# A change to a kernel

A Trainium2 kernel in raw Bass. Each change is traced through the code before it is run; then its result is given, and at the end why.

## The inputs

From the reference program:

~~~python
D_MODEL = 1024
BATCH = 1
SEQ = 512
DEPTH = 1
D_CONV = D_MODEL
CONV_A_WIDTH = 31
D_RNN = 1536
N_RNN_HEADS = 16
RNN_HEAD_DIM = D_RNN // N_RNN_HEADS
CONV_B_WIDTH = 4
LRU_C = 8.0
D_FF = 4 * D_MODEL
EPS = 1e-6
SPLITS = (D_CONV, D_CONV, D_RNN, D_RNN, D_MODEL, D_MODEL)
D_IN = sum(SPLITS)
DEPTH_2 = 2
N_A_LAYERS = DEPTH_2 // 2
N_B_LAYERS = DEPTH_2 - N_A_LAYERS
HGRN_EXPAND = 128
HGRN_HEADS = D_MODEL // HGRN_EXPAND
HGRN_DK = HGRN_EXPAND
HGRN_DV = D_MODEL // HGRN_HEADS
HGRN_CHUNK = 64
MLA_HEADS = 16
MLA_NOPE = 128
MLA_ROPE = 64
MLA_V = 128
MLA_Q_LORA = 256
MLA_KV_LORA = 256
ROPE_THETA = 10000.0
QBLOCK = 128
D_FF_2 = 4 * D_MODEL
_drawn_inputs = setup_inputs
def setup_inputs(seed=0):
    out = dict(first_inputs(seed))
    for name, value in second_inputs(seed + 1).items():
        if name != "x":
            out[name + "_2"] = value
    return out
def setup_inputs(seed=0):
    import zlib
    import numpy as np
    out = dict(_drawn_inputs(seed))
    spreads = {}
    factors = {'g_mix': 4.281,
     'conv_a_b': 2.858,
     'ln_g': 5.279,
     'ln_b': 6.024,
     'b_rg_a': 8.0,
     'b_rg_x': 8.0,
     'g_mlp': 2.754,
     'hgrn_norm_2': 3.411,
     'hgrn_g_norm_2': 4.615,
     'mla_norm_2': 8.0,
     'mla_q_norm_2': 8.0,
     'kv_in_norm_2': 8.0,
     'kv_norm_2': 8.0,
     'final_norm_2': 8.806,
     'mlp_norm_2': 3.877}
    for name, (base, spread) in spreads.items():
        noise = np.random.default_rng([zlib.crc32(name.encode()), seed]).standard_normal(out[name].shape)
        drawn = base * np.exp(spread * noise) if base else spread * noise
        out[name] = __import__('jax').numpy.asarray(drawn.astype(out[name].dtype))
    for name, factor in factors.items():
        out[name] = (out[name] * factor).astype(out[name].dtype)
    return out
~~~

## The kernel

This version passes the check below. Parts that the changes do not touch are left out, as marked.

~~~python
from contextlib import ExitStack
import numpy as np
import concourse.bass as bass
from concourse import mybir
P = 128
T = 512
TB = T // P
D = 1024
KD = D // P
D_RNN = 1536
RT = D_RNN // P
TAPS_A = 31
TAPS_B = 4
HEADS_H = 8
HEADS_M = 16
NOPE, ROPE = 128, 64
# ... lines 17 to 30 left out
VECTOR_WIDTHS = [
    ("g_mix", 8), ("b_in", 56), ("conv_a_b", 8), ("ln_g", 8), ("ln_b", 8), ("conv_b_b", 12),
# ... lines 33 to 35 left out
    ("conv_b_w", 48), ("conv_a_w", 248), ("eps", 1),
# ... lines 37 to 43 left out
CHUNKS = [("ug", 8), ("xb", 6), ("sb", 4), ("gb", 6), ("sa", 4), ("bandya", 8), ("bo", 8), ("wo", 4),
# ... lines 45 to 54 left out
def build_program(nc, a, out):
    ctx = ExitStack()
    with ctx:
# ... lines 58 to 73 left out
        tmp, a_tmp = place("tmp", [P, 4, T], F32)
        rst, a_rst = place("rst", [P, 2, T], F32)
        X, _ = place("X", [P, KD, T], F32)
        XH, a_xh = place("XH", [P, KD, T], F32R)
        XL, _ = place("XL", [P, KD, T], F32R)
        S = top[0]
        TILE = T * 4
        x_tm, _ = place("x_tm", [P, TB, D], F32, S)
        CO, _ = place("CO", [P, KD, T], F32, S)
        LR, _ = place("LR", [P, 6, T], F32, S)
        MH, _ = place("MH", [P, KD, T], F32R, S)
        V, _ = place("V", [P, RT, T], F32, S + 8 * TILE)
        VGH, _ = place("VGH", [P, RT, T], F32R, S + 8 * TILE)
        G, _ = place("G", [P, RT, T], F32, S + 20 * TILE)
        VGL, _ = place("VGL", [P, RT, T], F32R, S + 20 * TILE)
        XBR_MORE = RT * 4 * 4
        XBR, _ = place("XBR", [P, RT, 4 + T], F32, S + 20 * TILE)
        SBG, _ = place("SBG", [P, KD, T], F32, S + 32 * TILE + XBR_MORE)
        ML, _ = place("ML", [P, KD, T], F32R, S + 32 * TILE + XBR_MORE)
        GA, _ = place("GA", [P, KD, T], F32, S + 40 * TILE + XBR_MORE)
        M, _ = place("M", [P, KD, T], F32, S + 40 * TILE + XBR_MORE)
        PAD = TAPS_A - 1
        UP, _ = place("UP", [P, 2, PAD + T], F32, a_tmp + 2 * TILE)
        VH, _ = place("VH", [P, 3, T], F32R, a_tmp)
        VL, _ = place("VL", [P, 3, T], F32R, a_tmp + 3 * TILE)
        assert a_rst == a_tmp + 4 * TILE
        at_end = S + 48 * TILE + XBR_MORE
        FH, _ = place("FH", [P, KD, T], F32R, S)
        FL, _ = place("FL", [P, KD, T], F32R, S + KD * TILE)
        base = S
        OH, _ = place("OH", [P, KD, T], F32R, base)
        OL, _ = place("OL", [P, KD, T], F32R, base + 8 * TILE)
# ... lines 106 to 120 left out
        AH, _ = place("AH", [P, HEADS_M, T], F32R, a_xh)
        AL, _ = place("AL", [P, HEADS_M, T], F32R, S)
        base = S + 16 * TILE
        KN, _ = place("KN", [P, 4, T], F32, base)
        QN, _ = place("QN", [P, 4, T], F32, base + 4 * TILE)
        VT, _ = place("VT", [P, TB, 512], F32, base + 8 * TILE)
        TRIANGLE = TB * (TB + 1) // 2 * P
        PM, _ = place("PM", [P, 2, TRIANGLE], F32, base + 12 * TILE)
        PT, _ = place("PT", [P, TRIANGLE], F32, base + 17 * TILE)
        QR, _ = place("QR", [P, 4, T], F32, base + 20 * TILE)
        KR, _ = place("KR", [P, T], F32, base + 24 * TILE)
# ... lines 132 to 135 left out
        CKH, _ = place("CKH", [P, 2, T], F32R, base + 28 * TILE)
        CKL, _ = place("CKL", [P, 2, T], F32R, base + 30 * TILE)
        CQH, _ = place("CQH", [P, 2, T], F32R, a_tmp)
        CQL, _ = place("CQL", [P, 2, T], F32R, a_tmp + 2 * TILE)
        CQ, _ = place("CQ", [P, 8, T], F32, S + 8 * TILE)
        CK, _ = place("CK", [P, 8, T], F32, S)
# ... lines 142 to 146 left out
        ps = ctx.enter_context(nc.psum_tensor("ps", [P, 8, T], F32))
# ... lines 148 to 159 left out
        def s_(name):
            if name not in S_:
                S_[name] = sem(name)
            return S_[name]
        taken_over = {
            "a_exp": ("lru_b", RT), "a_mask": ("lru_e", RT), "a_max": ("lru_iv", RT), "a_nmax": ("lru_m", RT),
            "a_pm": ("lru_m1", RT), "a_pt": ("lru_r", RT), "a_ptc": ("lru_s", RT), "a_pv": ("lru_t", RT),
            "a_qk": ("lru_x", RT), "a_rs": ("vg_hi", RT), "ah_done": ("vg_t", RT), "al_done": ("vh_done", RT),
            "kn_done": ("vl_done", RT), "qn_done": ("gb_zz", RT), "qr_a": ("gb_p", RT),
            "qr_done": ("gb_th", RT), "qr_raw": ("gb_g", RT), "qr_swap": ("u_done", KD),
# ... lines 170 to 181 left out
        def signals(n, what):
# ... lines 183 to 186 left out
            if kind_of[n] == "scaled":
                if what in ("hi", "lo"):
                    return KD
                return 0 if n in ("n_hg", "n_mla") else {"sq": KD, "add": KD - 1, "mean": 1, "ln": 1, "inv": 1}[what]
# ... lines 191 to 200 left out
        def col(name, k=0, n=1):
            return vec[:, COLUMN[name] + k:COLUMN[name] + k + n]
        def dcol(name, k):
            return vec[:, bass.ds(k + COLUMN[name], 1)]
# ... lines 205 to 223 left out
        def inverse_act(act, n, width, dst=None):
            act.activation(rst[:, 0], ps[:, 7], ACT.Ln, bias=col("eps"), scale=1.0 / width).then_inc(sig(n, "ln"), 1)
            act.wait_ge(*at(n, "ln", 1))
            act.activation(rst[:, 1] if dst is None else dst, rst[:, 0], ACT.Exp, scale=-0.5)\
                .then_inc(sig(n, "inv"), 1)
        def norm_act(act, n, ready, split=True, first=None):
            for k in range(KD):
# ... lines 231 to 233 left out
                act.activation(tmp[:, k % 4], X[:, k], ACT.Square).then_inc(sig(n, "sq"), 1)
# ... lines 235 to 238 left out
            if split:
                for k in range(KD):
                    act.wait_ge(*at(n, "t", k + 1))
                    act.activation(XH[:, k], tmp[:, 2 + k % 2], ACT.Copy).then_inc(sig(n, "hi"), 1)
        def norm_pe(pe, n):
            for k in range(KD):
                pe.wait_ge(*at(n, "sq", k + 1))
                pe.matmul(ps[:, 7], ones[:], tmp[:, k % 4], start=k == 0, stop=k == KD - 1)\
                    .then_inc(sig(n, "mean"), 1)
        def norm_dve(dve, n, gain, off=0, split=True, invert=True):
            if invert:
                dve.wait_ge(*at(n, "inv", 1))
            for k in range(KD + 1):
                if k < KD:
                    if split and k >= 2:
                        dve.wait_ge(*at(n, "lo", k - 1))
                    dve.scalar_tensor_tensor(tmp[:, 2 + k % 2] if split else X[:, k], X[:, k],
                                             col(gain, off + k), rst[:, 1], ALU.mult, ALU.mult)\
                        .then_inc(sig(n, "t"), 1)
                if split and k >= 1:
                    dve.wait_ge(*at(n, "hi", k))
                    dve.tensor_tensor(XL[:, k - 1], tmp[:, 2 + (k - 1) % 2], XH[:, k - 1].bitcast(F32),
                                      ALU.subtract).then_inc(sig(n, "lo"), 1)
        def scaled_act(act, n, ready, gain, off=0, xh=XH, split=None):
            for k in range(KD):
# ... lines 264 to 266 left out
                act.activation(xh[:, k], X[:, k], ACT.Copy, scale=col(gain, off + k)).then_inc(sig(n, "hi"), 1)
        def squares_act(act, n, inverse=True):
            for k in range(KD):
                if k >= 4:
                    act.wait_ge(*at(n, "add", k - 4 + (k == 4)))
                act.activation(tmp[:, k % 4], X[:, k], ACT.Square).then_inc(sig(n, "sq"), 1)
# ... lines 273 to 277 left out
        def scaled_dve(dve, n, gain, off=0, xh=XH, xl=XL):
            for k in range(KD):
                dve.wait_ge(*at(n, "hi", k + 1))
                dve.scalar_tensor_tensor(xl[:, k], X[:, k], col(gain, off + k), xh[:, k].bitcast(F32), ALU.mult,
                                         ALU.subtract).then_inc(sig(n, "lo"), 1)
        def squares_dve(dve, n, inverse=True):
            for k in range(1, KD):
                dve.wait_ge(*at(n, "sq", k + 1))
                if k >= 2:
                    dve.wait_ge(*at(n, "add", k - 1))
                dve.tensor_tensor(rst[:, 0], rst[:, 0] if k >= 2 else tmp[:, 0], tmp[:, k % 4], ALU.add)\
                    .then_inc(sig(n, "add"), 1)
            if inverse:
                dve.wait_ge(*at(n, "inv", 1))
        def squares_pe(pe, n):
            pe.wait_ge(*at(n, "add", KD - 1))
# ... lines 294 to 296 left out
        def _(sp):
# ... lines 298 to 305 left out
            def load8(c, s, w, col0, row0=0, waited=False):
# ... lines 307 to 309 left out
                for h in range(2):
                    sp.dma_start(v[:, 4 * h:4 * h + 4],
                                 w[bass.ds(row0 + 512 * h, 512), bass.ds(col0, 256)]
                                 .rearrange("(k p) n -> p k n", p=P)).then_inc(raw_in[s], 16)
            def load1(c, s, w, col0, kt):
                slot_free(c)
                v = raw[:, s, 0:kt * P].rearrange("p (k n) -> p k n", k=kt)
                for h in range(2):
                    sp.dma_start(v[:, h * kt // 2:(h + 1) * kt // 2],
                                 w[h * kt * P // 2:(h + 1) * kt * P // 2, bass.ds(col0, P)]
# ... lines 320 to 332 left out
            load_pairs("gb", 3, 2 * D + D_RNN)
            load_pairs("sa", 2, 2 * D + 2 * D_RNN)
            c = FIRST["bandya"]
            with sp.Fori(0, 4) as i:
# ... lines 337 to 339 left out
                for gate, w in enumerate((a["w_rg_a"], a["w_rg_x"])):
                    for j in range(4):
                        r = 96 * j
                        while r < 96 * j + 96:
                            r1 = min(96 * j + 96, (r // P + 1) * P)
                            q = 96 * j
                            while q < 96 * j + 96:
                                q1 = min(96 * j + 96, (q // P + 1) * P)
                                b = 7 * gate + BAND.index((r // P, q // P))
                                sp.dma_start(
                                    raw[r % P:r % P + r1 - r, 0, b * P + q % P:b * P + q % P + q1 - q],
                                    w[bass.ds(i * 4 + j, 1), r - 96 * j:r1 - 96 * j,
# ... lines 352 to 362 left out
            with sp.Fori(0, 4) as i:
                for s in range(2):
                    load1(2 * i + c + s, s, a["w_b_out"], i * 256 + P * s, RT)
# ... lines 366 to 379 left out
            with sp.Fori(0, HEADS_H) as h:
                for s, ws in enumerate((("hgrn_w_q_2", "hgrn_w_f_2"), ("hgrn_w_g_2", "hgrn_w_i_2"))):
# ... lines 382 to 384 left out
                    for n, w in enumerate(ws):
                        sp.dma_start(v[:, :, n * P:(n + 1) * P],
                                     a[w][:, bass.ds(h * P, P)].rearrange("(k p) n -> p k n", p=P)).then_inc(raw_in[s], 16)
# ... lines 388 to 403 left out
            with sp.Fori(0, 4) as i:
                slot_free(2 * i + c)
                src = a["mla_w_uq_2"].rearrange("(k p) (h n) -> k p h n", p=P, n=NOPE + ROPE)
                for k in range(2):
                    sp.dma_start(raw[:, 0, k * 512:(k + 1) * 512].rearrange("p (h n) -> p h n", h=4),
                                 src[k][:, bass.ds(i * 4, 4), 0:NOPE]).then_inc(parts_in, 16)
                    sp.dma_start(raw[:, 0, 1024 + k * 256:1280 + k * 256].rearrange("p (h n) -> p h n", h=4),
                                 src[k][:, bass.ds(i * 4, 4), NOPE:NOPE + ROPE]).then_inc(parts_in, 16)
# ... lines 412 to 415 left out
                for h, w in enumerate(("kv_w_uk_2", "kv_w_uv_2")):
                    sp.dma_start(raw[:, 1, h * 1024:(h + 1) * 1024].rearrange("p (k n) -> p k n", k=2),
                                 a[w][:, bass.ds(i * 512, 512)].rearrange("(k p) n -> p k n", p=P))\
# ... lines 419 to 423 left out
            load_mlp(FIRST["mlp2"], a["mlp_w_up_2"][1], a["mlp_w_down_2"][1])
            for s in range(2):
                load8(N_CHUNKS + s, s, a["mlp_w_down_2"][1], 512 + 256 * s, 3 * Q_FF)
            for b, (ready, n) in enumerate((("y_act", 3), ("y_dve", 3), ("y_act", 4), ("y_dve", 4))):
                sp.wait_ge(s_(ready), n)
                sp.dma_start(out[0, b * P:(b + 1) * P], y_tm[:, b]).then_inc(out_done, 16)
            sp.wait_ge(out_done, 16 * TB)
        @block.gpsimd
        def _(pool):
            pool.sem_inc(lo_done, 2)
            def split_lo(c, s):
                pool.wait_ge(hi_done, c + 1)
                pool.tensor_tensor(w_lo[:, s], raw[:, s], w_hi[:, s].bitcast(F32), ALU.subtract)\
                    .then_inc(lo_done, 1)
            with pool.Fori(0, FIRST["bandya"] // 2 - 1) as i:
                for s in range(2):
                    split_lo(2 * i + s, s)
            split_lo(FIRST["bandya"] - 2, 0)
            pool.wait_ge(lo_done, 2 + FIRST["bandya"] - 1)
            pool.memset(raw[:, 0], 0.0).then_inc(band_zero, 1)
            split_lo(FIRST["bandya"] - 1, 1)
            with pool.Fori(FIRST["bandya"] // 2, N_CHUNKS // 2) as i:
                for s in range(2):
                    split_lo(2 * i + s, s)
        @block.scalar
        def _(act):
            def split_hi(c, s):
                act.wait_ge(raw_in[s], 16 * (c - s) + 32)
                act.wait_ge(halves, 2 * c + 2)
                act.activation(w_hi[:, s], raw[:, s], ACT.Copy).then_inc(hi_done, 1)
            for k in range(KD):
                act.wait_ge(s_("x_turned"), k + 1)
                act.activation(X[:, k], ps[:, k % 4], ACT.Copy).then_inc(s_("x_fm"), 1)
            act.wait_ge(consts_in, 32)
            act.sem_inc(s_("z_evac"), 4)
            norm_act(act, "n_mix", lambda k: (s_("x_fm"), k + 1), first=lambda: (split_hi(0, 0), split_hi(1, 1)))
            act.wait_ge(s_("lam_abs"), 2)
            act.activation(small[:, 24:36], small[:, 12:24], ACT.Exp, scale=-1.0).then_inc(s_("lam_e"), 1)
            ev = s_("z_evac")
            def four_columns(stage, i, dst, func, bias, off=0):
                c = FIRST[stage]
                for j in range(4):
                    act.wait_ge(halves, half_at(2 * i + c + j // 2, j % 2))
                    act.activation(dst[:, bass.ds(4 * i + j, 1), off:off + T], ps[:, j:j + 1], func,
                                   bias=dcol("b_in", 4 * i + bias + j)).then_inc(ev, 1)
                    if j % 2:
                        split_hi(2 * i + c + j // 2 + 2, j // 2)
            def columns(stage, iters, dst, func, bias, off=0):
                with act.Fori(0, iters) as i:
                    four_columns(stage, i, dst, func, bias, off)
            c = FIRST["ug"]
            with act.Fori(0, 4) as i:
                for j in range(4):
                    act.wait_ge(halves, half_at(2 * i + c + j // 2, j % 2))
                    act.activation((CO, GA)[j // 2][:, bass.ds(2 * i + j % 2, 1)], ps[:, j:j + 1],
                                   (ACT.Identity, ACT.Sigmoid)[j // 2],
                                   bias=dcol("b_in", 2 * i + KD * (j // 2) + j % 2)).then_inc(ev, 1)
                    if j % 2:
                        split_hi(2 * i + c + j // 2 + 2, j // 2)
            columns("xb", 3, XBR, ACT.Identity, 2 * KD, 4)
            columns("sb", 2, SBG, ACT.Sigmoid, 48)
            act.wait_ge(s_("v_done"), RT)
            def gelu_act(g):
                for j in range(3):
                    if g:
                        act.wait_ge(s_("gb_g"), 3 * g - 2 + j)
                    act.wait_ge(ev, 4 + 36 + 3 * g + j + 1)
                    act.activation(ps[:, 4 + j], G[:, 3 * g + j], ACT.Square).then_inc(s_("gb_zz"), 1)
                for j in range(3):
# ... lines 493 to 503 stand in the diff
                act.wait_ge(s_("xc_done"), k + 1)
                if k >= 4:
                    act.wait_ge(s_("xc_add"), max(k - 4, 1))
                act.activation(tmp[:, k % 4], CO[:, k], ACT.Square).then_inc(s_("xc_sq"), 1)
            c = FIRST["sa"]
            act.wait_ge(s_("u_done"), KD)
            for i in range(2):
                for j in range(4):
                    act.wait_ge(halves, half_at(2 * i + c + j // 2, j % 2))
                    act.activation(M[:, 4 * i + j], ps[:, j], ACT.Sigmoid, bias=col("b_in", 40 + 4 * i + j))\
                        .then_inc(ev, 1)
# ... lines 515 to 520 stand in the diff
                    act.activation(rst[:, 0], ps[:, 7], ACT.Ln, bias=col("eps"), scale=1.0 / D)\
                        .then_inc(s_("ln_inv"), 1)
                    act.wait_ge(s_("ln_inv"), 1)
                    act.activation(rst[:, 1], rst[:, 0], ACT.Exp, scale=-0.5).then_inc(s_("ln_inv"), 1)
                    for k in range(KD):
                        act.wait_ge(s_("ln_y"), k + 1)
                        if k >= 4:
                            act.wait_ge(s_("ln_u"), k - 3)
                        act.activation(tmp[:, k % 4], CO[:, k], ACT.Sigmoid, bias=col("ln_b", k)).then_inc(s_("ln_sg"), 1)
            act.wait_ge(halves, half_at(c + 3))
            for k in range(KD):
                act.wait_ge(s_("ln_u"), k + 1)
                act.activation(XH[:, k], CO[:, k], ACT.Copy).then_inc(s_("uh_done"), 1)
            c = FIRST["bandya"]
            act.wait_ge(s_("ch_done"), 2)
            act.wait_ge(s_("ul_done"), KD)
            with act.Fori(0, 4) as i:
                act.wait_ge(halves, half_at(2 * i + c))
                act.wait_ge(s_("lru_done"), 3 * i + 3)
                for j in range(3):
                    act.activation(LR[:, 3 + j], ps[:, 3 + j], ACT.Sigmoid, bias=dcol("b_rg_x", 3 * i + j))\
                        .then_inc(s_("lru_x"), 1)
                for j in range(3):
                    act.activation(LR[:, j], ps[:, j], ACT.Sigmoid, bias=dcol("b_rg_a", 3 * i + j))\
                        .then_inc(s_("lru_r"), 1)
                split_hi(2 * i + c + 2, 0)
                for j in range(3):
                    act.wait_ge(s_("lru_r"), 3 * i + j + 1)
                    act.wait_ge(s_("lru_iv"), 3 * i + j + 1)
                    act.activation(LR[:, 3 + j], LR[:, j], ACT.Tanh, scale=small[:, bass.ds(3 * i + 60 + j, 1)])\
                        .then_inc(s_("lru_t"), 1)
                for j in range(3):
                    act.wait_ge(s_("lru_t"), 3 * i + j + 1)
                    act.activation(LR[:, j], LR[:, j], ACT.Exp, scale=small[:, bass.ds(3 * i + 24 + j, 1)])\
                        .then_inc(s_("lru_e"), 1)
                for j in range(3):
                    act.activation(LR[:, 3 + j], LR[:, 3 + j], ACT.Sqrt, scale=-1.0).then_inc(s_("lru_s"), 1)
                split_hi(2 * i + c + 3, 1)
            c = FIRST["bo"]
            with act.Fori(0, 2) as i:
                for j in range(4):
                    act.wait_ge(s_("m_done"), 4 * i + j + 5)
                    act.activation(MH[:, bass.ds(4 * i + j, 1)], M[:, bass.ds(4 * i + j, 1)], ACT.Copy)\
                        .then_inc(s_("mh_done"), 1)
                    split_hi(4 * i + c + j + 2, j % 2)
            def ahead(c, n):
                with act.Fori(0, n - 1) as i:
                    for s in range(2):
                        split_hi(2 * i + c + s + 2, s)
                split_hi(c + 2 * n, 0)
            ahead(FIRST["wo"], 2)
            def mlp_act(n):
                c = FIRST[n]
                with act.Fori(0, 4) as q:
                    with act.Fori(0, 2) as i:
                        for j in range(4):
                            act.wait_ge(*at(n, "t", 8 * q + 4 * i + j + 5))
                            act.activation(FH[:, bass.ds(4 * i + j, 1)], tmp[:, j % 2:j % 2 + 1], ACT.Square)\
                                .then_inc(sig(n, "fh"), 1)
                            if j % 2:
                                split_hi(8 * q + 2 * i + c + j // 2 + 2, j // 2)
                    with act.Fori(0, 2) as i:
                        for s in range(2):
                            split_hi(8 * q + 2 * i + c + 6 + s, s)
            scaled_act(act, "n_mlp0", lambda k: at("wo", "x", k + 5), "g_mlp",
                       split=lambda: split_hi(FIRST["wo"] + 5, 1))
            squares_act(act, "n_mlp0")
            act.dma_start(HE[:, 0:2].rearrange("p l t -> p (l t)")[:, 0:MASK_COLUMNS], a["level_masks"])\
                .then_inc(consts_in, 16)
            act.dma_start(reset[:], a["reset"]).then_inc(consts_in, 16)
# ... lines 591 to 595 left out
            for k in range(KD):
                if k >= 2:
                    act.wait_ge(s_("f_add"), max(2 * k - 4, 2))
                act.activation(tmp[:, k % 2], X[:, k], ACT.Square).then_inc(s_("f_sq"), 1)
                act.activation(tmp[:, 2 + k % 2], X[:, k], ACT.Square, scale=col("g_final", k)).then_inc(s_("f_sq"), 1)
            act.wait_ge(s_("f_gain"), 2)
            act.activation(small[:, 88:96], small[:, 80:88], ACT.Sigmoid).then_inc(s_("lb_done"), 1)
            for n in range(2):
                act.wait_ge(s_("f_sums"), n + 1)
                act.activation(rst[:, n], ps[:, 7] if n == 0 else rst[:, 1], ACT.Ln, bias=col("eps"), scale=1.0 / D)\
# ... lines 606 to 632 left out
            def head_act(h, n, more=True):
# ... lines 634 to 641 left out
                act.activation(tmp[:, 0], ps[:, 6], ACT.Square).then_inc(s_("h_sq"), 1)
# ... lines 643 to 645 left out
                act.activation(rst[:, 0], ps[:, 7], ACT.Ln, bias=col("eps"), scale=1.0 / P).then_inc(s_("h_ms"), 1)
# ... lines 647 to 649 left out
                act.activation(OH[:, bass.ds(h, 1)], tmp[:, 1:2], ACT.Copy).then_inc(s_("oh_done"), 1)
# ... lines 651 to 694 left out
            with act.Fori(0, 4) as i:
# ... lines 696 to 721 left out
                def out_hi(h):
                    act.wait_ge(*att("a_pv", 4 * i + h + 2))
                    act.activation(AH[:, bass.ds(4 * i + h, 1)], ps[:, 6:7], ACT.Copy).then_inc(att("ah_done", 0)[0], 1)
                exps(0)
                for h in range(4):
                    if h < 3:
                        exps(h + 1)
                    turned(h)
                    out_hi(h)
            ahead(FIRST["mwo"], 4)
            scaled_act(act, "n_mlp2", lambda k: at("mwo", "x", k + 5), "mlp_norm_2", 8, XH2,
                       split=lambda: split_hi(FIRST["mwo"] + 9, 1))
            squares_act(act, "n_mlp2")
            mlp_act("mlp2")
            for k in range(KD):
                act.wait_ge(*at("mlp2", "dn", 28 + k + 1))
                if k >= 4:
                    act.wait_ge(s_("y_add"), max(k - 4, 1))
                act.activation(tmp[:, k % 4], X[:, k], ACT.Square).then_inc(s_("y_sq"), 1)
                act.activation(X[:, k], X[:, k], ACT.Copy, scale=col("final_norm_2", k)).then_inc(s_("y_gain"), 1)
            act.wait_ge(s_("y_mean"), 1)
            act.activation(small[:, 96:100], ps[:, 7, 0:TB], ACT.Ln, bias=col("eps"), scale=1.0 / D)\
                .then_inc(s_("y_inv"), 1)
            act.wait_ge(s_("y_inv"), 1)
            act.activation(small[:, 100:104], small[:, 96:100], ACT.Exp, scale=-0.5).then_inc(s_("y_inv"), 1)
            act.wait_ge(s_("y_inv"), 2)
            for n in range(0, 2 * TB, 2):
                act.wait_ge(s_("y_turned"), n + 1)
                act.activation(y_half(n), ps[:, Y_BANKS[n]], ACT.Copy, scale=small[:, 100 + n % TB:101 + n % TB])\
                    .then_inc(s_("y_act"), 1)
        @block.vector
        def _(dve):
            dve.memset(XBR[:, :, 0:4], 0.0).then_inc(s_("pads"), 1)
            dve.wait_ge(consts_in, 32)
            lam = Count(dve, "lam_abs")
            chain = Count(dve, "chain")
            nl, ab, e, sm = small[:, 0:12], small[:, 12:24], small[:, 24:36], small[:, 36:48]
            zz, rr, ch = small[:, 48:60], small[:, 72:84], small[:, 60:72]
            lam.put(dve.tensor_scalar(nl, col("lam", 0, 12), -1.0, None, ALU.mult))
            lam.wait()
            lam.put(dve.tensor_tensor(ab, nl, col("lam", 0, 12), ALU.max))
            norm_dve(dve, "n_mix", "g_mix")
            lc = chain
            dve.wait_ge(s_("lam_e"), 1)
            lc.put(dve.tensor_scalar(sm, e, 2.0, None, ALU.add))
            lc.wait()
            lc.put(dve.reciprocal(rr, sm))
            lc.wait()
            lc.put(dve.tensor_tensor(zz, e, rr, ALU.mult))
            lc.wait()
            lc.put(dve.tensor_tensor(sm, zz, zz, ALU.mult))
            lc.wait()
            lc.put(dve.tensor_scalar(rr, sm, 1.0 / 17, None, ALU.mult))
            for n in range(15, 1, -2):
                lc.wait()
                lc.put(dve.scalar_tensor_tensor(rr, rr, 1.0 / n, sm, ALU.add, ALU.mult))
            lc.wait()
            lc.put(dve.scalar_tensor_tensor(rr, rr, 1.0, zz, ALU.add, ALU.mult))
            lc.put(dve.tensor_scalar(nl, nl, 0.0, -4.0, ALU.max, ALU.mult))
            lc.wait()
            dve.scalar_tensor_tensor(ch, rr, -8.0, nl, ALU.mult, ALU.add).then_inc(s_("ch_done"), 1)
            dve.wait_ge(s_("ch_done"), 1)
            dve.tensor_scalar(e, ch, 2.0, None, ALU.mult).then_inc(s_("ch_done"), 1)
            dve.wait_ge(*at("n_mix", "lo", KD))
            dve.memset(UP[:, :, 0:PAD], 0.0).then_inc(s_("pads"), 1)
            dve.wait_ge(s_("pads"), 2)
            cs = s_("conv")
            ev = s_("z_evac")
            def conv_a(i):
                for n in range(2):
                    t = bass.ds(2 * i + n, 1)
                    dve.wait_ge(ev, 4 * i + 7 + n)
                    dve.tensor_tensor(UP[:, n:n + 1, PAD:PAD + T], CO[:, t], GA[:, t], ALU.mult).then_inc(s_("u_done"), 1)
# ... lines 795 to 801 stand in the diff
                            dve.wait_ge(s_("u_done"), 2 * i + n + 1)
                            dve.tensor_scalar(acc, src, w, dcol("conv_a_b", 2 * i + n), ALU.mult, ALU.add).then_inc(cs, 1)
                        elif tap == 1:
# ... lines 805 to 833 stand in the diff
                    w = ps[:, 4 + j]
                    dve.wait_ge(s_("gb_zz"), 3 * g + j + 1)
                    dve.tensor_scalar(w, w, 0.044715, 1.0, ALU.mult, ALU.add).then_inc(s_("gb_q"), 1)
                for j in range(3):
                    w = ps[:, 4 + j]
                    dve.wait_ge(s_("gb_q"), 3 * g + j + 1)
                    dve.tensor_tensor(w, w, G[:, 3 * g + j], ALU.mult).then_inc(s_("gb_p"), 1)
                for j in range(3):
# ... lines 842 to 848 stand in the diff
                dve.tensor_tensor(CO[:, k], CO[:, k], rst[:, 1], ALU.subtract).then_inc(s_("xc_done"), 1)
            for k in range(1, KD):
                dve.wait_ge(s_("xc_sq"), k + 1)
                if k >= 2:
# ... lines 853 to 858 stand in the diff
                dve.scalar_tensor_tensor(CO[:, k], CO[:, k], col("ln_g", k), rst[:, 1], ALU.mult, ALU.mult)\
                    .then_inc(s_("ln_y"), 1)
            for k in range(KD):
                dve.wait_ge(s_("ln_sg"), k + 1)
                dve.scalar_tensor_tensor(CO[:, k], CO[:, k], col("ln_b", k), tmp[:, k % 4], ALU.add, ALU.mult)\
                    .then_inc(s_("ln_u"), 1)
            c = FIRST["bandya"]
            def gate_input(i):
                for j in range(3):
                    dve.tensor_scalar(VH[:, j:j + 1], V[:, bass.ds(3 * i + j, 1)], 1.0, None, ALU.mult).then_inc(s_("vh_done"), 1)
                for j in range(3):
                    dve.wait_ge(s_("vh_done"), 3 * i + j + 1)
                    dve.tensor_tensor(VL[:, j:j + 1], V[:, bass.ds(3 * i + j, 1)], VH[:, j:j + 1].bitcast(F32),
                                      ALU.subtract).then_inc(s_("vl_done"), 1)
            dve.sem_inc(s_("lru_done"), 3)
            dve.sem_inc(s_("ma_done"), 2)
            dve.wait_ge(s_("ln_u"), KD)
            gate_input(0)
            for k in range(KD):
                dve.wait_ge(s_("uh_done"), k + 1)
                dve.tensor_tensor(XL[:, k], CO[:, k], XH[:, k].bitcast(F32), ALU.subtract).then_inc(s_("ul_done"), 1)
            def group(i, last=False):
                tiles = [(j, bass.ds(3 * i + j, 1), 3 * i + j + 1) for j in range(3)]
                dve.wait_ge(halves, half_at(2 * i + c))
                if not last:
                    gate_input(i + 1)
                for j, t, n in tiles:
                    dve.wait_ge(s_("lru_x"), n)
                    dve.wait_ge(s_("vl_done"), n)
                    dve.tensor_tensor(V[:, t], LR[:, 3 + j:4 + j], V[:, t], ALU.mult).then_inc(s_("lru_iv"), 1)
                for j in range(2):
                    dve.wait_ge(halves, half_at(2 * i + c + 1, j))
                    m = M[:, bass.ds(2 * i + j, 1)]
                    dve.tensor_tensor(m, m, ps[:, 6 + j:7 + j], ALU.mult).then_inc(s_("ma_done"), 1)
                for j, t, n in tiles:
                    dve.wait_ge(s_("lru_e"), n)
                    dve.wait_ge(s_("lru_s"), n)
                    dve.scalar_tensor_tensor(LR[:, 3 + j], LR[:, j], 1.0, LR[:, 3 + j], ALU.add, ALU.mult)\
                        .then_inc(s_("lru_m"), 1)
                for j, t, n in tiles:
                    dve.wait_ge(s_("lru_m"), n)
                    dve.memset(LR[:, 3 + j, 0:1], 1.0).then_inc(s_("lru_m1"), 1)
                for j, t, n in tiles:
                    dve.wait_ge(s_("lru_m1"), n)
                    dve.wait_ge(s_("lru_iv"), n)
                    dve.tensor_tensor(V[:, t], V[:, t], LR[:, 3 + j:4 + j], ALU.mult).then_inc(s_("lru_b"), 1)
                for j, t, n in tiles:
                    dve.wait_ge(s_("lru_b"), n)
                    v = V[:, t].rearrange("p a t -> p (a t)")
                    dve.tensor_tensor_scan(v, LR[:, j], v, 0.0, ALU.mult, ALU.add).then_inc(s_("lru_done"), 1)
                for j, t, n in tiles:
                    dve.wait_ge(s_("lru_done"), 3 * i + j + 4)
                    dve.scalar_tensor_tensor(G[:, t], G[:, t], 0.5, V[:, t], ALU.mult, ALU.mult).then_inc(s_("vg_t"), 1)
                for j, t, n in tiles:
                    dve.wait_ge(s_("vg_t"), n)
                    dve.tensor_scalar(VGH[:, t], G[:, t], 1.0, None, ALU.mult).then_inc(s_("vg_hi"), 1)
                for j, t, n in tiles:
                    dve.wait_ge(s_("vg_hi"), n)
                    dve.tensor_tensor(VGL[:, t], G[:, t], VGH[:, t].bitcast(F32), ALU.subtract).then_inc(s_("vg_lo"), 1)
            with dve.Fori(0, 3) as i:
                group(i)
            group(3, last=True)
            dve.wait_ge(s_("vg_lo"), RT)
            dve.sem_inc(s_("m_done"), 4)
            dve.sem_inc(s_("yb_evac"), 4)
            c = FIRST["bo"]
            with dve.Fori(0, 2) as i:
                for j in range(4):
                    t = bass.ds(4 * i + j, 1)
# ... lines 928 to 931 left out
                    dve.tensor_tensor(M[:, t], M[:, t], SBG[:, t], ALU.add).then_inc(s_("m_done"), 1)
                    dve.wait_ge(s_("mh_done"), 4 * i + j + 1)
                    dve.tensor_tensor(ML[:, t], M[:, t], MH[:, t].bitcast(F32), ALU.subtract).then_inc(s_("ml_done"), 1)
            def residual(n, c, per, banks_free):
# ... lines 936 to 938 left out
                with dve.Fori(0, 2) as i:
                    for j in range(4):
                        dve.wait_ge(halves, half_at(2 * i + c + j // 2, j % 2) if per == 2 else half_at(4 * i + c + j))
                        dve.tensor_tensor(X[:, bass.ds(4 * i + j, 1)], X[:, bass.ds(4 * i + j, 1)], ps[:, j:j + 1], ALU.add)\
                            .then_inc(xs, 1)
            def mlp_dve(n):
                c = FIRST[n]
                with dve.Fori(0, 4) as q:
                    with dve.Fori(0, 2) as i:
                        for j in range(4):
                            f = 8 * q + 4 * i + j
                            t, t2 = tmp[:, j % 2:j % 2 + 1], tmp[:, 2 + j % 2:3 + j % 2]
# ... lines 951 to 958 left out
                            dve.tensor_tensor(FL[:, bass.ds(4 * i + j, 1)], t2, FH[:, bass.ds(4 * i + j, 1)].bitcast(F32),
                                              ALU.subtract).then_inc(sig(n, "fl"), 1)
                    with dve.Fori(0, 2) as i:
                        for j in range(4):
                            dve.wait_ge(halves, half_at(8 * q + 2 * i + c + 4 + j // 2, j % 2))
                            dve.tensor_tensor(X[:, bass.ds(4 * i + j, 1)], X[:, bass.ds(4 * i + j, 1)], ps[:, j:j + 1],
                                              ALU.add).then_inc(sig(n, "dn"), 1)
# ... lines 966 to 975 left out
            dve.tensor_tensor(small[:, 48:56], col("g_final", 0, 8), col("hgrn_norm_2", 0, 8), ALU.mult)\
                .then_inc(s_("f_gain"), 1)
            dve.tensor_tensor(small[:, 80:88], col("hgrn_lb_logits_2", 0, 8), col("hgrn_lb_logits_2", 8, 8), ALU.subtract)\
# ... lines 979 to 985 left out
            for k in range(1, KD):
                for n, acc in enumerate((HZ, HF)):
# ... lines 988 to 990 left out
                    dve.tensor_tensor(acc[:], acc[:] if k >= 2 else tmp[:, 2 * n], tmp[:, 2 * n + k % 2], ALU.add)\
# ... lines 992 to 1001 left out
            dve.tensor_scalar(small[:, 112:120], small[:, 88:96], -1.0, 1.0, ALU.mult, ALU.add).then_inc(s_("h_ready"), 1)
# ... lines 1003 to 1031 left out
            def decays_dve(h, n):
# ... lines 1033 to 1036 left out
                dve.tensor_scalar(HF[:], HF[:], small[:, bass.ds(h + 112, 1)], small[:, bass.ds(h + 88, 1)],
                                  ALU.mult, ALU.add).then_inc(hc, 1)
                dve.wait_ge(hc, 2 * h + 1)
                dve.tensor_scalar(HK[:], HF[:], -1.0, 1.0, ALU.mult, ALU.add).then_inc(hc, 1)
# ... lines 1041 to 1044 left out
                dve.tensor_tensor_scan(b, reset[:], b, 0.0, ALU.mult, ALU.add).then_inc(s_("h_scan"), 1)
# ... lines 1046 to 1073 left out
            def head_dve(h, n, more=True):
# ... lines 1075 to 1083 left out
                for b_ in range(3):
# ... lines 1085 to 1087 left out
                    else:
                        dve.wait_ge(s_("h_s"), 3 * h + b_)
                        dve.scalar_tensor_tensor(HS[:, b_], HS[:, b_ - 1], HEB[:, n, b_ * P + P - 1:b_ * P + P], st,
                                                 ALU.mult, ALU.add).then_inc(s_("h_s"), 1)
# ... lines 1092 to 1094 left out
                dve.scalar_tensor_tensor(tmp[:, 1], ps[:, 6], col("hgrn_g_norm_2"), rst[:, 1], ALU.mult, ALU.mult)\
                    .then_inc(s_("h_t1"), 1)
                dve.wait_ge(s_("h_t1"), h + 2)
                dve.tensor_tensor(tmp[:, 1], tmp[:, 1], HGATE[:, n], ALU.mult).then_inc(s_("h_t2"), 1)
                dve.wait_ge(s_("oh_done"), h + 1)
                dve.tensor_tensor(OL[:, bass.ds(h, 1)], tmp[:, 1:2], OH[:, bass.ds(h, 1)].bitcast(F32), ALU.subtract)\
# ... lines 1101 to 1107 left out
            for k in range(KD):
                dve.scalar_tensor_tensor(X[:, k], X[:, k], col("g_final", k), rst[:, 0], ALU.mult, ALU.mult)\
# ... lines 1110 to 1127 left out
            def small_norm_dve(n, W, gain, hi, lo):
                dve.wait_ge(*at(n, "inv", 1))
                for k in range(2):
                    dve.scalar_tensor_tensor(W[:, 2 + k], W[:, k], col(gain, k), W[:, 6], ALU.mult, ALU.mult)\
# ... lines 1132 to 1147 left out
            kc.put(dve.tensor_tensor(KR[:], KR[:], CK[:, 7], ALU.add))
# ... lines 1149 to 1153 left out
            with dve.Fori(0, 4) as i:
                for h in range(2):
# ... lines 1156 to 1160 left out
                    dve.tensor_tensor(QR[:, h], QR[:, h], rst[:, 0], ALU.add).then_inc(att("qr_done", 0)[0], 1)
                    dve.wait_ge(*att("qr_done", 2 * i + h + 1))
                def row_max(h):
                    for b in range(TB):
# ... lines 1165 to 1167 left out
                        dve.tensor_tensor(dg, dg, neg_t[:], ALU.add).then_inc(att("a_mask", 0)[0], 1)
# ... lines 1169 to 1184 left out
                for h in range(4):
# ... lines 1186 to 1189 left out
                    dve.tensor_tensor(AL[:, bass.ds(4 * i + h, 1)], ps[:, 6:7], AH[:, bass.ds(4 * i + h, 1)].bitcast(F32),
# ... lines 1191 to 1194 left out
            for k in range(1, KD):
# ... lines 1196 to 1198 left out
                dve.tensor_tensor(rst[:, 0], rst[:, 0] if k >= 2 else tmp[:, 0], tmp[:, k % 4], ALU.add)\
# ... lines 1200 to 1206 left out
        def _(pe):
# ... lines 1208 to 1216 left out
            def product(dst, his, los, xh, xl, start=True, stop=True):
                n = len(his)
                for k in range(n):
                    pe.matmul(dst, his[k], xh[k], start=start and k == 0, stop=False)
                    pe.matmul(dst, his[k], xl[k], start=False, stop=False)
                    mm = pe.matmul(dst, los[k], xh[k], start=False, stop=stop and k == n - 1)
                return mm
            def product_x(dst, his, los, xh, xl, start=True, stop=True):
                n = len(his)
                for k in range(n):
                    pe.matmul(dst, xh[k], his[k], start=start and k == 0, stop=False)
                    pe.matmul(dst, xh[k], los[k], start=False, stop=False)
                    mm = pe.matmul(dst, xl[k], his[k], start=False, stop=stop and k == n - 1)
# ... lines 1230 to 1236 left out
            def pair(s, bank, xh, xl, ready=None):
                h = [w8(w_hi, s, n) for n in range(2)]
                l = [w8(w_lo, s, n) for n in range(2)]
                for k in range(KD):
                    if ready is not None:
                        pe.wait_ge(*ready(k))
                    for n in range(2):
                        dst = ps[:, bank + n]
                        pe.matmul(dst, h[n][k], xh[:, k], start=k == 0, stop=False)
                        pe.matmul(dst, h[n][k], xl[:, k], start=False, stop=False)
                        mm = pe.matmul(dst, l[n][k], xh[:, k], start=False, stop=k == KD - 1)
# ... lines 1248 to 1266 left out
            plain(FIRST["gb"], 3, z_bank(36), XH, XL)
            pe.wait_ge(s_("conv"), KD * (TAPS_A + 1))
            for k in range(KD):
                mm = pe.matmul(ps[:, 7], ones[:], CO[:, k], start=k == 0, stop=k == KD - 1)
# ... lines 1271 to 1284 left out
            pe.wait_ge(s_("gb_g"), RT)
# ... lines 1286 to 1317 left out
            single(FIRST["bo"], RT, lambda v: (s_("yb_evac"), v), VGH, VGL, BO_BANKS, lambda k: (s_("vg_lo"), k + 1))
# ... lines 1319 to 1365 left out
            def head_pe(h, n, more=True):
# ... lines 1367 to 1410 left out
                pe.matmul(ps[:, 7], ones[:], tmp[:, 0], start=True, stop=True).then_inc(s_("h_mean"), 1)
# ... lines 1412 to 1458 left out
            with pe.Fori(0, 4) as i:
                def part(t, s, at, k, step, n):
# ... lines 1461 to 1463 left out
                for h in range(4):
                    mm = product(ps[:, h], part(w_hi, 0, h * P, 2, 512, P), part(w_lo, 0, h * P, 2, 512, P),
                                 tiles(CQH, 2), tiles(CQL, 2))
                mm.then_inc(halves, 1)
                for h in range(2):
                    mm = product(ps[:, 4 + h], part(w_hi, 0, 1024 + h * P, 2, 256, P),
                                 part(w_lo, 0, 1024 + h * P, 2, 256, P), tiles(CQH, 2), tiles(CQL, 2))
                mm.then_inc(halves, 1)
                chunk_in(2 * i + c + 1)
                for h in range(4):
# ... lines 1474 to 1476 left out
                    mm = product(ps[:, h], part(w_hi, 1, h * P, 2, 512, P), part(w_lo, 1, h * P, 2, 512, P),
# ... lines 1478 to 1485 left out
                for b in range(TB):
                    if b == 2:
                        pe.wait_ge(*att("qr_done", 2 * i + 2))
                    mm = product_x(ps[:, 4 + b], part(w_hi, 1, 1024, 2, 512, 512), part(w_lo, 1, 1024, 2, 512, 512),
# ... lines 1490 to 1567 left out
def pack_vectors(inputs):
    cols = []
    for name, n in VECTOR_WIDTHS:
        if name == "eps":
            v = np.full((P, 1), EPS, np.float32)
        elif name in ("conv_a_w", "conv_b_w"):
# ... lines 1574 to 1598 left out
~~~

## The check

Each version is built for the chip and then run in the instruction-level simulator with its race detector on. The run must end, and the outputs must be finite and agree with the reference within bounds. A version can fail by a data race, a semaphore race, a deadlock, NaN or inf, wrong values, a read of memory that it has not written, or a refusal by the build. The simulator fills memory that was never written with NaN and refuses most reads of bytes that still belong to an earlier tile.

## Change 1, to the kernel above

~~~diff
--- before.py
+++ after.py
@@ -493,11 +493,10 @@
                     act.wait_ge(s_("gb_p"), 3 * g + j + 1)
                     act.activation(ps[:, 4 + j], ps[:, 4 + j], ACT.Tanh, scale=0.7978845608028654)\
                         .then_inc(s_("gb_th"), 1)
-            columns("gb", 2, G, ACT.Identity, 28)
+            columns("gb", 3, G, ACT.Identity, 28)
+            act.wait_ge(s_("conv"), KD * (TAPS_A + 1))
             gelu_act(0)
             gelu_act(1)
-            four_columns("gb", 2, G, ACT.Identity, 28)
-            gelu_act(2)
             act.wait_ge(s_("mu_mm"), 1)
             act.activation(rst[:, 1], ps[:, 7], ACT.Copy, scale=1.0 / D).then_inc(s_("mu_done"), 1)
             for k in range(KD):
@@ -515,6 +514,7 @@
                     if j % 2:
                         split_hi(2 * i + c + j // 2 + 2, j // 2)
                         if (i, j) == (0, 1):
+                            gelu_act(2)
                             gelu_act(3)
                 if i == 0:
                     act.wait_ge(s_("var_mm"), 1)
@@ -795,7 +795,8 @@
                 base = i * (2 * TAPS_A + 2)
                 for tap in range(TAPS_A):
                     for n in range(2):
-                        acc = CO[:, bass.ds(2 * i + n, 1)] if tap % 2 == 0 else tmp[:, n:n + 1]
+                        acc = ps[:, 4 + 2 * (tap % 2) + n:5 + 2 * (tap % 2) + n]
+                        dst = tmp[:, n:n + 1] if tap == TAPS_A - 2 else acc
                         src = UP[:, n:n + 1, tap:tap + T]
                         w = dcol("conv_a_w", (2 * i + n) * TAPS_A + tap)
                         if tap == 0:
@@ -805,29 +806,33 @@
                             dve.tensor_scalar(acc, src, w, None, ALU.mult).then_inc(cs, 1)
                         else:
                             dve.wait_ge(cs, base + 2 * (tap - 2) + n + 1)
-                            dve.scalar_tensor_tensor(acc, src, w, acc, ALU.mult, ALU.add).then_inc(cs, 1)
+                            dve.scalar_tensor_tensor(dst, src, w, acc, ALU.mult, ALU.add).then_inc(cs, 1)
                 for n in range(2):
                     t = bass.ds(2 * i + n, 1)
                     dve.wait_ge(cs, base + 2 * (TAPS_A - 1) + n + 1)
-                    dve.tensor_tensor(CO[:, t], CO[:, t], tmp[:, n:n + 1], ALU.add).then_inc(cs, 1)
+                    dve.tensor_tensor(CO[:, t], ps[:, 4 + n:5 + n], tmp[:, n:n + 1], ALU.add).then_inc(cs, 1)
                 dve.wait_ge(cs, base + 2 * TAPS_A + 2)
             with dve.Fori(0, 3) as i:
                 conv_a(i)
-            with dve.Fori(0, 3) as i:
+            for i in range(3):
                 for k in range(TAPS_B):
                     for j in range(4):
                         t = 4 * i + j
-                        src = XBR[:, bass.ds(t, 1), 1 + k:1 + k + T]
-                        w = dcol("conv_b_w", t * 4 + k)
-                        acc = V[:, bass.ds(t, 1)]
+                        src = XBR[:, t, 1 + k:1 + k + T]
+                        w = col("conv_b_w", t * 4 + k)
+                        acc = ps[:, 4 + j]
+                        dst = acc if k < TAPS_B - 1 else V[:, t]
                         part = s_("v_part")
                         if k == 0:
                             dve.wait_ge(ev, t + 16 + 5)
-                            dve.tensor_scalar(acc, src, w, dcol("conv_b_b", t), ALU.mult, ALU.add).then_inc(part, 1)
+                            if i:
+                                dve.wait_ge(s_("v_done"), 4 * i - 3 + j)
+                            dve.tensor_scalar(acc, src, w, col("conv_b_b", t), ALU.mult, ALU.add).then_inc(part, 1)
                         else:
                             dve.wait_ge(part, 12 * i + 4 * (k - 1) + j + 1)
-                            dve.scalar_tensor_tensor(acc, src, w, acc, ALU.mult, ALU.add)\
+                            dve.scalar_tensor_tensor(dst, src, w, acc, ALU.mult, ALU.add)\
                                 .then_inc(part if k < TAPS_B - 1 else s_("v_done"), 1)
+            dve.wait_ge(s_("v_done"), RT)
             conv_a(3)
             def gelu_dve(g):
                 for j in range(3):
@@ -842,7 +847,7 @@
                     dve.wait_ge(s_("gb_th"), 3 * g + j + 1)
                     dve.scalar_tensor_tensor(G[:, 3 * g + j], ps[:, 4 + j], 1.0, G[:, 3 * g + j], ALU.add, ALU.mult)\
                         .then_inc(s_("gb_g"), 1)
-            for g in range(3):
+            for g in range(2):
                 gelu_dve(g)
             dve.wait_ge(s_("mu_done"), 1)
             for k in range(KD):
@@ -853,6 +858,7 @@
                     dve.wait_ge(s_("xc_add"), k - 1)
                 dve.tensor_tensor(rst[:, 0], rst[:, 0] if k >= 2 else tmp[:, 0], tmp[:, k % 4], ALU.add)\
                     .then_inc(s_("xc_add"), 1)
+            gelu_dve(2)
             gelu_dve(3)
             dve.wait_ge(s_("ln_inv"), 2)
             for k in range(KD):
~~~

### Trace

1. Hunks in order.
 - ACT, gelu area: `columns("gb", 3, ...)` replaces two trips plus a later `four_columns`. A wait on `conv` for KD * 32 = 256 is added, and `gelu_act(2)` leaves.
 - ACT, `sa` loop: `gelu_act(2)` goes in before `gelu_act(3)` at (i, j) == (0, 1).
 - DVE `conv_a`: accumulators move from CO and `tmp` to PSUM banks 4+n (even taps) and 6+n (odd taps). Tap 29 writes `tmp[:, n]`, and the final add reads bank 4+n.
 - DVE conv_b: the loop is unrolled in Python. Accumulators are banks 4+j, the last tap writes V, a `v_done` wait is added for i > 0, and another for RT is added after the loop.
 - DVE: `gelu_dve(2)` moves after the `xc_add` loop.

2. `conv_a` taps, trip i = 0, base = 0. Tap 0 writes bank 4+n (counts 1, 2) and tap 1 writes bank 6+n (counts 3, 4). Tap 2 waits `base + 2 * (tap - 2) + n + 1` = 1+n, which is tap 0 of that n. Tap 29 waits 2*27+n+1 = 55+n, which is tap 27, reads bank 6+n and writes `tmp[:, n]` at counts 59 and 60. Tap 30 waits 57+n, which is tap 28, and writes bank 4+n at 61 and 62. The final add waits 61+n, which is past tap 29's count of 59+n, so both inputs are complete. It reaches 64. The odd chain's last value exists only in `tmp`, and that is what the add reads. Correct.

3. Can trip i+1 overwrite a bank or `tmp` still being read? The trip ends with `dve.wait_ge(cs, base + 2 * TAPS_A + 2)`, that is base+64. Trip 2 has base 128 and ends at 192; trip 3 has base 192 and ends at 256. Tap 0 and tap 1 of the next trip, and conv_b's first write to bank 4, come after that. Since one engine issues these increments in order, the count covers all earlier ones.

4. CO as destination. CO[2i+n] is read by the UP product, and tap 0 of that n waits `u_done` 2i+n+1. The write to CO now happens only at the final add, far later. No earlier read of CO as an accumulator remains in the taps.

5. Operand legality. `scalar_tensor_tensor(dst, src, w, acc, ...)` takes UP from SBUF and acc from PSUM, and the final add takes one PSUM and one SBUF input. The Trainium skill's PSUM page allows a VectorE instruction at most one tensor input from PSUM and requires 4-byte writes; `ps` and `tmp` are F32. Shapes: `ps[:, 4:5]` is [P, 1, T], as are `UP[:, n:n + 1, tap:tap + T]` and `CO[:, t]`. Each operand stays inside one 2 KiB bank. All operands start at partition 0.

6. Who else touches banks 4 to 7 while DVE convolves? The x transposes are read from `ps[:, k % 4]`. The `n_mix` mean is in bank 7, read by `inverse_act`'s Ln. The Exp waits `ln` and raises `inv`; DVE waits `inv` in `norm_dve` and later `n_mix` `lo` KD, so bank 7 is released before the first tap. The ug, xb, sb and gb columns are evacuated by ACT from `ps[:, j]`, banks 0 to 3. PE's lines around `z_bank` are left out, but those results must land where ACT reads them. The skill warns that two engines in one bank and quadrant collide; here the banks differ.

7. End of the convolution towards ACT and PE. ACT's Square writes banks 4 to 6 in `gelu_act(0)`. Could that meet conv_a(3)? The added `act.wait_ge(s_("conv"), KD * (TAPS_A + 1))` needs 256, the very last final add. PE's sum into bank 7 has its own `pe.wait_ge(s_("conv"), KD * (TAPS_A + 1))`, and the first matmul uses start=True, so DVE's leftovers in bank 7 are overwritten. Both doors are shut by the same count.

8. conv_b, trip 0: k = 0, j = 0 waits `ev` 21 (4 + 16 ug + 1) and writes bank 4. k = 1 waits part 1+j, k = 2 waits 5+j, k = 3 waits 9+j and writes V[j], raising `v_done`. Trip 1, k = 0 waits `v_done` 4-3+j = 1+j, exactly the reader of bank 4+j; k = 1 waits part 13+j. Trip 2 waits 5+j, and its last tap waits part 24+8+j+1 = 33+j out of 36. After it, `v_done` 12 is awaited before conv_a(3) rewrites bank 4. Integer `XBR[:, t, ...]`, `V[:, t]` and `ps[:, 4 + j]` are all [P, T]. `col` gives [P, 1]. Indices reach t*4+k = 47 of 48.

9. Does the third gb trip overwrite live XBR? G shares XBR's bytes. ACT still runs `act.wait_ge(s_("v_done"), RT)` before the gb columns, and the last tap's V write comes after its XBR read. conv_a(3) touches UP, CO, GA, `tmp` and PSUM, none of them under G (S+20 to S+32 tiles).

10. `ev` counts. Before gb the value is 4 + 36 = 40; after three trips it is 52. `gelu_act(2)` waits 47 to 49 and `gelu_act(3)` 50 to 52: met. The order of `split_hi` calls is unchanged, as the third trip still comes directly after the second among splits, so slots, `hi_done` and `halves` keep their sequence.

11. Deadlock check. ACT gelu 0 and 1 pair with DVE's `for g in range(2)`, both before `mu_mm`/`mu_done`; PE's mean needs only `conv`. DVE then gives `xc_done`, ACT the eight `xc_sq`, and DVE the seven `xc_add`. ACT enters `sa`, evacuates columns 0 and 1, and calls `gelu_act(2)`: it waits `gb_g` 4 to 6, already given by `gelu_dve(1)`. Its Tanh waits `gb_p` 7 to 9 from `gelu_dve(2)`, which DVE reaches after `xc_add` with nothing else to wait for. `gelu_act(3)` waits `gb_g` 7 to 9, then `gelu_dve(3)` follows. Only then does DVE wait `ln_inv` 2, which ACT raises later in the i == 0 branch. No cycle closes.

12. Does the moved gelu(2) collide with PE? `sa` is read from banks 0 to 3, and the variance is read from bank 7. The later work in banks 4 to 6 lies behind `pe.wait_ge(s_("gb_g"), RT)`, still 12. PE lines 1271 to 1284 are left out, but gelu(3) occupied the same banks at that point and nothing there changed. Gelu touches neither `tmp` nor `rst`, so the xc sums are undisturbed.

13. `tmp` against ACT. The first `xc_sq` write to tmp[:, 0] needs `xc_done`, which descends from `mu_done`, `mu_mm` and `conv` 256. Semaphore totals for `conv` (256), `v_part` (36), `v_done`, `gb_*` (12) are the same, so the names in `taken_over` that reuse them keep their offsets.

14. Weighing: no fault was found. The riskiest new access is ACT's Square into bank 4 after conv_a(3) has used it, closed by the added `conv` wait for 256. Next is the rewrite of bank 4+j in conv_b, closed by `dve.wait_ge(s_("v_done"), 4 * i - 3 + j)`. What remains uncertain is the hidden PE lines. The forecast is that the version passes.

Verdict before the run: it passes the check (chance of passing: 90 in 100).

### Result

The version passed the check. It also gave the right result on a Trainium2 chip.

## Why change 1 passed

A near version failed with a data race:

~~~text
RaceCondition: Single-core race (core 0)
WRITE(ps) without proper synchronization with prior op READ(ps) which is DVE instruction #247, but this WRITE is only synchronized with DVE instructions through #246.
[cut]
~~~

From that version to this one:

~~~diff
--- before.py
+++ after.py
@@ -815,20 +815,23 @@
             with dve.Fori(0, 3) as i:
                 conv_a(i)
-            with dve.Fori(0, 3) as i:
+            for i in range(3):
                 for k in range(TAPS_B):
                     for j in range(4):
                         t = 4 * i + j
-                        src = XBR[:, bass.ds(t, 1), 1 + k:1 + k + T]
-                        w = dcol("conv_b_w", t * 4 + k)
-                        acc = ps[:, 4 + j:5 + j]
-                        dst = acc if k < TAPS_B - 1 else V[:, bass.ds(t, 1)]
+                        src = XBR[:, t, 1 + k:1 + k + T]
+                        w = col("conv_b_w", t * 4 + k)
+                        acc = ps[:, 4 + j]
+                        dst = acc if k < TAPS_B - 1 else V[:, t]
                         part = s_("v_part")
                         if k == 0:
                             dve.wait_ge(ev, t + 16 + 5)
-                            dve.tensor_scalar(acc, src, w, dcol("conv_b_b", t), ALU.mult, ALU.add).then_inc(part, 1)
+                            if i:
+                                dve.wait_ge(s_("v_done"), 4 * i - 3 + j)
+                            dve.tensor_scalar(acc, src, w, col("conv_b_b", t), ALU.mult, ALU.add).then_inc(part, 1)
                         else:
                             dve.wait_ge(part, 12 * i + 4 * (k - 1) + j + 1)
                             dve.scalar_tensor_tensor(dst, src, w, acc, ALU.mult, ALU.add)\
                                 .then_inc(part if k < TAPS_B - 1 else s_("v_done"), 1)
+            dve.wait_ge(s_("v_done"), RT)
             conv_a(3)
             def gelu_dve(g):
~~~

The easiest place to break is the reuse of banks 4 to 7 by conv_b. The k = 3 tap writes V but still reads `acc`, bank 4+j, and raises `v_done`, not `v_part`. The next trip's k = 0 tap overwrites that bank, and its `ev` wait counts ACT evacuations only.

This version closes it with `dve.wait_ge(s_("v_done"), 4 * i - 3 + j)`. Trip 1 waits 1+j and trip 2 waits 5+j, exactly the k = 3 tap on the same bank one trip earlier. `dve.wait_ge(s_("v_done"), RT)` covers the last four readers before `conv_a(3)` rewrites bank 4.

The near version lacks both waits. Its message says a WRITE(ps) is not synchronized with the READ(ps) of DVE #247, only with DVE work through #246. The k = 3 tap at j = 3 waits `v_part` for the last k = 2 tap, so the first unordered reader is the k = 3 tap at j = 0. Likely that is #247, and the write is the next k = 0 tap; the message does not name the writer.

The deciding rule follows from the message and the lines that differ, which add waits on DVE alone: the checker wants a wait or an explicit drain even between two DVE instructions when one overwrites what the other reads, and program order on DVE is not enough for it. The near version on a chip: not run.

The trace in hindsight. The forecast was right. Step 8 decided it: it matched `v_done` 1+j and 5+j to the earlier readers of bank 4+j and noted the wait for 12 before conv_a(3). Step 14 ranked ACT's Square into bank 4 first and this bank rewrite second; the near run failed in conv_b's lines. Steps 6 and 12 rested on left-out PE lines. The pass shows that those lines caused no failure in the simulator, and the separate chip run gave the right result.

To carry over. When an accumulator moves into a PSUM bank that later trips reuse, check that the next trip's first write comes after a wait or an explicit drain that covers the last instruction that reads the bank, even on the same engine and even when that instruction writes elsewhere.
